# A change to a kernel

A Trainium2 kernel in raw Bass. Each change is traced through the code before it is run; then its result is given, and at the end why.

## The inputs

From the reference program:

~~~python
D_MODEL = 1024
BATCH = 1
SEQ = 1024
DEPTH = 1
D_MIX = D_MODEL
CONV_WIDTH = D_MIX // 2
CONV_K = 3
RWKV_WIDTH = D_MIX - CONV_WIDTH
RWKV_HEAD = 64
RWKV_HEADS = RWKV_WIDTH // RWKV_HEAD
LORA_DECAY = 64
LORA_ICLR = 64
LORA_GATE = 128
RWKV_COLS = 3 * RWKV_WIDTH + LORA_DECAY + LORA_ICLR + LORA_GATE
IN_COLS = 3 * CONV_WIDTH + RWKV_COLS
N_EXPERTS = 32
TOP_K = 4
D_FF = D_MODEL
SWIGLU_LIMIT = 7.0
SWIGLU_ALPHA = 1.702
EXPERT_BLOCK = 128
RMS_EPS = 1e-5
GN_EPS = 64e-5
kernel_name = "hybrid_shortconv_rwkv7_moe_block"
_drawn_inputs = setup_inputs
def setup_inputs(seed: int = 0) -> dict:
    key = jax.random.key(seed)
    ks = jax.random.split(key, 26)
    f32 = jnp.float32
    L, D, H, N = DEPTH, D_MODEL, RWKV_HEADS, RWKV_HEAD
    def nrm(k, shape, scale):
        return jax.random.normal(k, shape, f32) * scale
    return {
        "x": nrm(ks[0], (BATCH, SEQ, D), 1.0),
        "norm_mix_w": 1.0 + nrm(ks[1], (L, D), 0.02),
        "w_in": nrm(ks[2], (L, D, IN_COLS), D ** -0.5),
        "conv_w": nrm(ks[3], (L, CONV_K, CONV_WIDTH), CONV_K ** -0.5),
        "mu_shift": jax.random.uniform(ks[4], (L, RWKV_COLS), f32, 0.0, 1.0),
        "w0": jax.random.uniform(ks[5], (L, RWKV_WIDTH), f32, -6.0, 1.0),
        "w_decay_up": nrm(ks[6], (L, LORA_DECAY, RWKV_WIDTH), 0.1),
        "a0": nrm(ks[7], (L, RWKV_WIDTH), 0.3),
        "w_iclr_up": nrm(ks[8], (L, LORA_ICLR, RWKV_WIDTH), 0.1),
        "w_gate_up": nrm(ks[9], (L, LORA_GATE, RWKV_WIDTH), LORA_GATE ** -0.5),
        "k_k": 0.85 + nrm(ks[10], (L, RWKV_WIDTH), 0.05),
        "k_a": 1.0 + nrm(ks[11], (L, RWKV_WIDTH), 0.05),
        "r_k": nrm(ks[12], (L, H, N), 0.1),
        "ln_x_w": 1.0 + nrm(ks[13], (L, RWKV_WIDTH), 0.02),
        "ln_x_b": nrm(ks[14], (L, RWKV_WIDTH), 0.02),
        "w_out": nrm(ks[15], (L, D_MIX, D), D_MIX ** -0.5),
        "norm_ffn_w": 1.0 + nrm(ks[16], (L, D), 0.02),
        "router_w": nrm(ks[17], (L, D, N_EXPERTS), D ** -0.5),
        "router_b": nrm(ks[18], (L, N_EXPERTS), 0.01),
        "gu_w": nrm(ks[19], (L, N_EXPERTS, D, 2 * D_FF), D ** -0.5),
        "gu_b": nrm(ks[20], (L, N_EXPERTS, 2 * D_FF), 0.01),
        "dn_w": nrm(ks[21], (L, N_EXPERTS, D_FF, D), D_FF ** -0.5),
        "dn_b": nrm(ks[22], (L, N_EXPERTS, D), 0.01),
        "norm_final_w": 1.0 + nrm(ks[23], (D,), 0.02),
    }
def setup_inputs(seed=0):
    import zlib
    import numpy as np
    out = dict(_drawn_inputs(seed))
    spreads = {}
    factors = {'ln_x_b': 3.048, 'gu_b': 8.0, 'dn_b': 8.0, 'norm_final_w': 2.907}
    for name, (base, spread) in spreads.items():
        noise = np.random.default_rng([zlib.crc32(name.encode()), seed]).standard_normal(out[name].shape)
        drawn = base * np.exp(spread * noise) if base else spread * noise
        out[name] = __import__('jax').numpy.asarray(drawn.astype(out[name].dtype))
    for name, factor in factors.items():
        out[name] = (out[name] * factor).astype(out[name].dtype)
    return out
~~~

## The kernel

This version passes the check below. Parts that the changes do not touch are left out, as marked.

~~~python
import concourse.bass as bass
from concourse import mybir
from contextlib import ExitStack
import math
import numpy as np
FP = mybir.dt.float32
I32 = mybir.dt.int32
ALU = mybir.AluOpType
ACT = mybir.ActivationFunctionType
AX = mybir.AxisListType
P = 128
T = 1024
D = 1024
KT = D // P
TT = T // P
HALF = 512
CONV = 512
RW = 512
RT = RW // P
N = 64
L = 64
NCH = T // L
LORA = 64
E = 32
TOPK = 4
F = 1024
C = 160
REST = C - P
SIZES = [P, 144, C]
PIECES = P // REST
PW = D // PIECES
ENTRY = 2 + 2 * PIECES
FETCH_BLOCK = 256
ROUNDS = -(-T // C)
LIST = ROUNDS * C
TRASH = C
RMS_EPS = 1e-5
GN_EPS = 64e-5
KAPPA = math.exp(-0.5)
LIMIT = 7.0
ALPHA = 1.702
LEVELS = [2, 4, 8, 16, 32]
MU, W0, A0, KKW, KAW, RKW, LNW, LNB, CVW = 0, 14, 18, 22, 26, 30, 34, 38, 42
NWM = 54
NPRM = NWM + KT
K_ID, K_ONES2, K_MG, K_ID2, K_M1, K_ME, K_M1T = 0, 128, 256, 384, 448, 512, 832
K_MIX = 896
K_TRI, K_ALL, K_EXP = K_MIX, K_MIX + 128, K_MIX + 256
K_POS, K_TOK, K_PIECE = K_MIX + 288, K_MIX + 288 + 2 * P, K_MIX + 288 + 2 * P + 2 * TT
NCONST = K_PIECE + 1
def constants():
# ... lines 52 to 61 left out
    def off(b, row, col):
        return (row // b % 2 == 1) & (col // b == row // b - 1)
    c[:, K_M1:K_M1 + L] = off(1, pl, t)
    for n, b in enumerate(LEVELS):
# ... lines 66 to 75 left out
    c[:, K_PIECE:K_PIECE + 1] = PIECES * 2 * T + p // REST
    return c
def entries(row):
    v = np.zeros(row.shape + (ENTRY,), np.int32)
    v[..., 0] = row
    for g in range(PIECES):
        v[..., 2 + 2 * g] = PIECES * row + g
    return v
class Chain:
    def __init__(self, eng, sem, base=0):
        self.eng, self.sem, self.base, self.n = eng, sem, base, 0
    def link(self, ins):
        self.n += 1
        ins.then_inc(self.sem, 1)
        self.eng.wait_ge(self.sem, self.base + self.n)
def build(nc, x, w_in_t, prm_d, lora_d, wgate_d, normw_d, w_out, router_w, router_b, gub_d, gu_w, dn_w,
          dn_b, consts_d, list0_d, entry_d, out, conv_d, bonus_d, xn_d, acc_d, list_d):
    ctx = ExitStack()
    with ctx:
        def sem(name):
            return ctx.enter_context(nc.semaphore(name))
        def sb(name, shape, dt=FP):
            return ctx.enter_context(nc.sbuf_tensor(name, shape, dt))
        arena = sb("arena", [P, 196 * 256])
        def at(kb, *shape):
            n = math.prod(shape)
            o = int(kb * 256)
            v = arena[:, o:o + n]
            if len(shape) == 2:
                v = v.rearrange("p (a b) -> p a b", b=shape[1])
            elif len(shape) == 3:
                v = v.rearrange("p (a b c) -> p a b c", b=shape[1], c=shape[2])
            elif len(shape) == 4:
                v = v.rearrange("p (a b c d) -> p a b c d", b=shape[1], c=shape[2], d=shape[3])
            return v
        ps = ctx.enter_context(nc.psum_tensor("ps", [P, 8, HALF], FP))
        cst = sb("cst", [P, K_MIX])
        prm = sb("prm_sb", [P, NPRM])
        omka = sb("omka", [P, RT])
        stat = sb("stat", [P, 3, TT])
        cL = sb("cL", [P, RT, NCH])
        ident = cst[:, K_ID:K_ID + P]
        ones2 = cst[:, K_ONES2:K_ONES2 + P]
# ... lines 119 to 121 left out
        AR = at(0, RT, NCH, 2, L)
        BK = at(32, RT, NCH, 2, L)
        V = at(64, RT, T)
# ... lines 125 to 134 left out
        lora = at(189, RW)
        sdg = at(192, T)
        YF = at(96, RT, T)
        CB = 28
        ARc, BKc, BKs = ([at(128 + CB * s + o, RT, 2, L) for s in range(2)] for o in (0, 2, 4))
        MTs, TTst, UTs = ([at(128 + CB * s + o, RT, L) for s in range(2)] for o in (6, 8, 10))
        Gm, = ([at(128 + CB * s + o, 2 * RT, 2 * L) for s in range(2)] for o in (14,))
        BKt, SAV = ([at(128 + CB * s + o, 2 * RT, L) for s in range(2)] for o in (18, 20))
        Vc, Tst, Est, NVs = ([at(128 + CB * s + o, RT, L) for s in range(2)] for o in (22, 23, 24, 25))
        MAt = [at(128 + CB * s + 26, 2, RT, L) for s in range(2)]
        St = [at(184 + s, RT, L) for s in range(2)]
        Sc = at(186, RT, L)
        mixT = at(128, 2 * RT, T)
        bonus_in = at(112, RT, T)
        gn_sq, gn_sd = ([at(64 + 8 * s + o, T) for s in range(2)] for o in (0, 4))
        wgate = at(167, RW)
        centre = sb("centre", [P, P])
        woA, woB = at(80, RT, D), at(176, RT, D)
        h_sb = at(96, TT, D)
        xres = [at(64 + 4 * s, D) for s in range(2)]
        sqj2 = at(72, D)
        xn2 = [at(76, D), at(172, D)]
        xn2T = [at(160 + 4 * s, KT, P) for s in range(2)]
        nw2 = at(168, D)
        rw = at(192, KT, E)
        lg, rk = at(193, E), at(193.125, E)
        hots = [at(193.5 + s * 0.125, E) for s in range(2)]
        prod4 = at(195, TOPK, E)
        hot4 = [at(194 + s * 0.5, TOPK, E) for s in range(2)]
        rb = at(193.875, E)
        cst2 = sb("cst2", [P, NCONST - K_MIX])
        tri, ones, iexp, ipos, itok, ipiece = (cst2[:, a - K_MIX:b - K_MIX] for a, b in (
            (K_TRI, K_ALL), (K_ALL, K_EXP), (K_EXP, K_POS), (K_POS, K_TOK), (K_TOK, K_PIECE), (K_PIECE, NCONST)))
        sel = at(56, TT, 2 * P)
        eoff = sb("eoff", [P, E])
        seen = sb("seen", [P, E])
        topv = sb("topv", [P, TT, 8])
        topi = sb("topi", [P, 8], mybir.dt.uint32)
        topf = sb("topf", [P, TOPK])
        gates = sb("gates", [P, TT, TOPK])
        small = sb("small", [P, 8])
        gneps = sb("gneps", [P, 1])
        spare = sb("spare", [P, 1])
        gsum = sb("gsum", [P, TT])
        slot_f = sb("slot_f", [P, TOPK])
        slot_i = sb("slot_i", [P, TT, TOPK], I32)
        entry = sb("entry", [P, TT, TOPK, ENTRY], I32)
        flags = sb("flags", [P, 8], I32)
        size_f = at(194, ROUNDS, E)
        left = at(193.75, E)
        size_i = sb("size_i", [P, ROUNDS, E + 1], I32)
        stat2 = sb("stat2", [P, 3, TT])
        stat3 = sb("stat3", [P, 3, TT])
        wslot = [at(o, KT, HALF) for o in (0, 16, 32, 64, 80, 96)]
        xg = at(48, D)
        xg2 = at(52, PW)
        xT = at(136, KT, C)
        actT = at(144, KT, C)
        dnb, dnb2 = at(152, D), at(156, PW)
        Yt = at(160, D)
        Y2 = at(164, PW)
        gub = at(168, E * 2 * KT)
        gub1 = at(170, E * 2 * KT)
        gt, lt, sgm = ([at(172 + 2 * k + s, C) for s in range(2)] for k in range(3))
        idx_g = sb("idx_g", [P, 2], I32)
        idx_g2 = sb("idx_g2", [P, 2], I32)
        idx_s = sb("idx_s", [P, 2], I32)
        idx_s2 = sb("idx_s2", [P, 2], I32)
        hf = at(0, TT, D)
        fin = at(32, TT, D)
        nw3 = at(186, D)
        sqj3 = at(68, D)
        GROUP = 2
        GROUPS = TT // GROUP
        s_x = [sem(f"x_then_sums_in{g}") for g in range(4)]
        s_par = sem("params_in")
        s_sq = sem("squares")
        s_ms = sem("mean_square")
        s_rt = sem("root")
        s_xn = sem("x_normalised")
        s_tr = sem("x_transposed")
        s_te = sem("xT_evacuated_act")
        s_tv = sem("xT_evacuated_dve")
        s_w = [sem(f"w_in{k}") for k in range(3)]
        s_pj = sem("projected")
        s_pc = sem("praw_copied")
        s_pu = sem("praw_used")
        s_lo = sem("lora_acts")
        s_pm = sem("prep_products")
        s_sg = sem("sigmoids")
        s_cu = sem("cumulated")
        s_ex = sem("exps")
        s_kk = sem("kk_ready")
        s_sk = sem("kk_squared")
        s_nr = sem("norms")
        s_td = sem("tile_done")
        s_rk = sem("rk_ready")
        s_bu = sem("bonus_made")
        s_bo = [sem(f"bonus_out{k}") for k in range(2)]
        s_dv = sem("dve_step")
        s_ccp = sem("cc_copied")
# ... lines 236 to 282 left out
        CODE_SHIFT = 32
        SHARED = 6
        NR = 2 + 3 * RT
        def decay_products(i):
            return 8 * i - 2 if i else 0
        def iclr_products(i):
            return 8 * i + 2 if i else 2
        def norm_products(i):
            return 8 * i + 4
        def bonus_products(i):
            return 8 * i + 8 if i < RT - 1 else 8 * i + 6
        def weights_of(e, u):
            src = gu_w[bass.ds(4 * e + u, 1)] if u < 4 else dn_w[bass.ds(2 * e + u - 4, 1)]
            return src.rearrange("a p k n -> (a p) k n")
        def rounds(eng, body):
            body(0)
            eng.wait_ge(s_flag, 1)
            with eng.Fori(1, ROUNDS) as r:
                need = eng.value_load(flags[0:1, bass.ds(r, 1)], min_val=0, max_val=1)
                with eng.If(need > 0):
                    body(r)
        block = ctx.enter_context(nc.Block())
        def ring_pair(n):
            return 2 * (n % 3)
        @block.sync
        def _(sp):
# ... lines 309 to 319 left out
            for j in range(3):
                sp.wait_ge(s_pj, 2 * (NR + j - 2))
                sp.dma_start(win[:, (NR + j) % 3, :], w_in_t[NR + j]).then_inc(s_wcv[j], 16)
            with sp.Fori(1, RT) as i:
                for j in range(3):
                    sp.wait_ge(s_pcv, 6 * i + 2 * j - 4)
                    sp.dma_start(win[:, (NR + j) % 3, :],
                                 w_in_t[bass.ds(NR + 3 * i + j, 1)].rearrange("a p n -> (a p) n")
                                 ).then_inc(s_wcv[j], 16)
            sp.wait_ge(s_z, 2)
            def stage_bkv(c, s):
                sp.dma_start(BKc[s], BK[:, :, bass.ds(c, 1), :, :].rearrange("p r c k t -> p (r c) k t")
                             ).then_inc(s_st[s], 16)
                sp.dma_start(Vc[s], V[:, :, bass.ds(c * L, L)]).then_inc(s_st[s], 16)
            def stage_ar(c, s):
                sp.dma_start(ARc[s], AR[:, :, bass.ds(c, 1), :, :].rearrange("p r c k t -> p (r c) k t")
                             ).then_inc(s_st[s], 16)
            for s in range(2):
# ... lines 338 to 344 left out
            sp.dma_start(woA, w_out[0:RW, :].rearrange("(k p) n -> p k n", p=P)).then_inc(s_wo, 16)
            with sp.Fori(0, NCH // 2 - 1) as it:
                for s in range(2):
                    sp.wait_ge(s_bs, 2 * it + s + 1)
# ... lines 349 to 379 left out
            def bias_in(e):
                row = dn_b[e:e + 1, :] if isinstance(e, int) else dn_b[bass.ds(e, 1), :]
                sp.dma_start(dnb, row.to_broadcast([P, D])).then_inc(s_db, 16)
                for g in range(PIECES):
                    sp.dma_start(dnb2[g * REST:(g + 1) * REST, :],
                                 row[:, g * PW:(g + 1) * PW].to_broadcast([REST, PW])).then_inc(s_db, 16)
# ... lines 386 to 395 left out
            def expert_weights(lo, r):
                with sp.Fori(lo, E) as e:
                    for u in range(6):
                        n = r * E + e
                        if u < 4:
                            sp.wait_ge(s_gu, 8 * n + 2 * u - 6)
                        else:
                            sp.wait_ge(s_dn, 3 * n)
                        sp.dma_start(wslot[u], weights_of(e, u)).then_inc(s_wt[u], 16)
                    sp.wait_ge(s_ye, 3 * n + 6)
                    bias_in(e)
            rounds(sp, lambda r: expert_weights(1 if isinstance(r, int) else 0, r))
            sp.wait_ge(s_md, 1)
            for g in range(GROUPS):
# ... lines 410 to 418 left out
        def _(pool):
# ... lines 420 to 429 left out
            for k in range(2):
                pool.wait_ge(s_bo[k], 16 * RT // 2)
            with pool.Fori(0, RT) as i:
                pool.wait_ge(s_cd, 2 * i + 3)
                pool.dma_start(conv_d[bass.ds(i, 1)].rearrange("a p n -> (a p) n"), conv_st[:, 0, :]).then_inc(s_cvo, 16)
                pool.wait_ge(s_cvo, 16 * i + 16)
                pool.sem_inc(s_cvr, 1)
            pool.wait_ge(s_z, 2)
            bd1 = cst[:, K_M1T:K_M1T + L].unsqueeze(1).to_broadcast([P, RT, L])
            i2 = cst[:, K_ID2:K_ID2 + L].unsqueeze(1).to_broadcast([P, RT, L])
            with pool.Fori(0, NCH // 2) as it:
                for s in range(2):
                    pool.wait_ge(s_mt, 2 * it + s + 1)
# ... lines 443 to 457 left out
            def slots_out(t):
                pool.wait_ge(s_slot, t + 1)
                for k in range(TOPK):
                    pool.indirect_dma_start(list_d, bass.IndirectOffsetOnAxis(ap=slot_i[:, t, k:k + 1], axis=0),
                                            entry[:, t, k, :], None).then_inc(s_ls, 16)
            def list_in(e, r, big, little, sem_in):
                o = e * LIST + r * C
                pool.dma_start(big[:, :], list_d[bass.ds(o, P), 0:2]).then_inc(sem_in, 16)
                pool.dma_start(little[:, :], list_d[bass.ds(o + P, REST), 2:ENTRY].rearrange("j (g c) -> g j c", c=2)
                               ).then_inc(sem_in, 16)
            def gather(e, r, m):
                pool.wait_ge(s_gx, 32 * m)
                pool.sem_inc(s_pool_apart, 1)
                list_in(e, r, idx_g, idx_g2, s_ig)
                pool.wait_ge(s_ig, 32 * m)
                pool.wait_ge(s_xt, 3 * m)
                gather_listed()
            def gather_listed():
                pool.sem_inc(s_pool_apart, 1)
                pool.indirect_dma_start(xg, None, xn_d, bass.IndirectOffsetOnAxis(ap=idx_g[:, 0:1], axis=0),
                                        bounds_check=T - 1, oob_is_err=False).then_inc(s_gx, 16)
                pool.indirect_dma_start(xg2, None, xn_pieces, bass.IndirectOffsetOnAxis(ap=idx_g2[:, 0:1], axis=0),
                                        bounds_check=PIECES * T - 1, oob_is_err=False).then_inc(s_gx, 16)
            def rows_out(e, r, free):
# ... lines 482 to 489 left out
                pool.sem_inc(s_pool_apart, 1)
                pool.indirect_dma_start(acc_d, bass.IndirectOffsetOnAxis(ap=idx_s[:, 0:1], axis=0), Yt, None,
                                        compute_op=ALU.add).then_inc(s_sc, 16)
                pool.indirect_dma_start(acc_pieces, bass.IndirectOffsetOnAxis(ap=idx_s2[:, 0:1], axis=0), Y2, None,
                                        compute_op=ALU.add).then_inc(s_sc, 16)
            def expert_rows(r):
                if isinstance(r, int):
                    for t in range(TT - 2):
                        slots_out(t)
# ... lines 499 to 506 left out
                    rows_out(0, r, True)
                    with pool.Fori(1, E) as e:
                        rows_out(e, r, False)
                else:
                    gather(0, r, r * (E + 1))
                    with pool.Fori(0, E) as e:
                        rows_out(e, r, False)
                    pool.wait_ge(s_sc, 32 * (r * E + E))
# ... lines 515 to 518 left out
        def _(act):
            def root_of(g):
                act.wait_ge(s_ms, g + 1)
                nc.scalar.activation(stat[:, 1, 2 * g:2 * g + 2], stat[:, 1, 2 * g:2 * g + 2], ACT.Sqrt).then_inc(s_rt, 1)
            def evacuate_act(t):
                act.wait_ge(s_tr, 2 * t + 1)
                for k in range(4):
                    last = nc.scalar.activation(xnT[:, k, t * P:(t + 1) * P],
                                                ps[:, 4 + 2 * (t % 2), k * P:(k + 1) * P], ACT.Copy,
                                                scale=prm[:, NWM + k:NWM + k + 1])
                last.then_inc(s_te, 1)
# ... lines 530 to 540 left out
            def copy_raw(n):
                for h in range(2):
                    act.wait_ge(s_pj, 2 * n + h + 1 if n >= 2 else 2 * h + n + 1)
                    if h == 0 and n >= 2:
                        act.wait_ge(s_pu, n - 1)
                    nc.scalar.copy(praw[:, n % 2, 1 + h * HALF:1 + (h + 1) * HALF],
                                   ps[:, ring_pair(n) + h, :]).then_inc(s_pc, 1)
# ... lines 548 to 553 left out
            def norm_root(i):
                for h in range(2):
                    act.wait_ge(s_pm, norm_products(i) + h + 1)
                    nc.scalar.activation(W8[:, h * HALF:(h + 1) * HALF], ps[:, 6 + h, :], ACT.Sqrt).then_inc(s_nr, 1)
# ... lines 558 to 583 left out
            norm_root(RT - 1)
            with act.Fori(0, RT) as i:
                for h in range(2):
                    act.wait_ge(s_pcv, 6 * i + h + 1)
# ... lines 588 to 593 left out
            act.wait_ge(s_z, 2)
            with act.Fori(0, NCH // 2) as it:
                for s in range(2):
                    b = 4 * s
# ... lines 598 to 623 left out
                for s in range(2):
# ... lines 625 to 627 left out
                    act.wait_ge(s_y[s], it + 2)
                    nc.scalar.copy(YF[:, :, bass.ds((2 * it + s) * L, L)],
                                   ps[:, 4 * s + 1, 0:RT * L].rearrange("p (r i) -> p r i", i=L)).then_inc(s_yc[s], 1)
            def square(i):
                for h in range(2):
                    act.wait_ge(s_cn, 2 * i + h + 1)
                    nc.scalar.activation(gn_sq[i % 2][:, h * HALF:(h + 1) * HALF], ps[:, 2 * (i % 2) + h, :],
                                         ACT.Square).then_inc(s_ysq, 1)
# ... lines 636 to 671 left out
            def copy_xT(m):
                for q in range(2):
                    act.wait_ge(s_xt, 3 * m + q + 1)
                    nc.scalar.copy(xT[:, 4 * q:4 * q + 4, 0:P], ps[:, 4 + q, :].rearrange("p (k c) -> p k c", c=P)
                                   ).then_inc(s_xe, 1)
                act.wait_ge(s_xt, 3 * m + 3)
                nc.scalar.copy(xT.rearrange("p (g k) c -> p k g c", k=2)[:, :, :, P:C],
                               ps[:, 7, 0:2 * P].rearrange("p (k g j) -> p k g j", k=2, g=PIECES)).then_inc(s_xe, 1)
            def expert_act(r):
                copy_xT(r * (E + 1))
                with act.Fori(0, E) as e:
                    n = r * E + e
                    for f in range(KT):
# ... lines 685 to 705 left out
        def _(dve):
            ch = Chain(dve, s_dv)
            nwm = prm[:, NWM:NWM + KT]
            def evacuate_dve(t):
                dve.wait_ge(s_tr, 2 * t + 2)
                src = ps[:, 4 + 2 * (t % 2):6 + 2 * (t % 2), :].rearrange("p b (k t) -> p (b k) t", t=P)
                k = 0 if t % 2 else 4
                nc.vector.tensor_tensor(xnT[:, k:KT, t * P:(t + 1) * P], src[:, k:KT, :],
                                        nwm[:, k:KT].unsqueeze(2).to_broadcast([P, KT - k, P]), ALU.mult
                                        ).then_inc(s_tv, 1)
# ... lines 716 to 734 left out
            def shift(n, dst, wait=None):
                dve.wait_ge(s_pc, 2 * n + 2)
                if n == 0:
                    dve.wait_ge(s_pz, 1)
                now, past = praw[:, n % 2, 1:1 + T], praw[:, n % 2, 0:T]
                ch.link(nc.vector.tensor_tensor(W6, past, now, ALU.subtract))
                mu = {0: 12, 1: 13}.get(n, (n - 2) % 3 * RT + (n - 2) // 3)
                nc.vector.scalar_tensor_tensor(out=dst, in0=W6, scalar=prm[:, MU + mu:MU + mu + 1], in1=now,
                                               op0=ALU.mult, op1=ALU.add).then_inc(s_pu, 1)
                dve.wait_ge(s_pu, n + 1)
            shift(0, tdwa)
            shift(1, sdg)
            def bonus_product(i):
                dve.wait_ge(s_pm, bonus_products(i) + 2)
                if i >= 2:
                    dve.wait_ge(s_bo[i % 2], 16 * (i // 2))
                nc.vector.tensor_tensor(bonus_st[:, i % 2, 0:HALF], ps[:, 6, :], V[:, i, 0:HALF], ALU.mult)
                nc.vector.tensor_tensor(bonus_st[:, i % 2, HALF:T], ps[:, 7, :], V[:, i, HALF:T],
                                        ALU.mult).then_inc(s_bu, 1)
# ... lines 754 to 791 left out
            ch.link(nc.vector.memset(u_cv[:, 0:2], 0.0))
            with dve.Fori(0, RT) as i:
                cc = Chain(dve, s_cds, i * 3)
                w = [prm[:, bass.ds(CVW + i * 3 + j, 1)] for j in range(3)]
                for h in range(2):
                    dve.wait_ge(s_ccp, 2 * i + h + 2)
# ... lines 798 to 821 left out
            i2 = cst[:, K_ID2:K_ID2 + L].unsqueeze(1).to_broadcast([P, RT, L])
            with dve.Fori(0, NCH // 2) as it:
                cc = Chain(dve, s_cst, it * 2)
                for s in range(2):
                    b = 4 * s
                    dve.wait_ge(s_st[s], 48 * it + 48)
                    if s == 0:
                        dve.wait_ge(s_s[1], it + 1)
                    decay = cL[:, :, bass.ds(2 * it + s, 1)].unsqueeze(3).to_broadcast([P, RT, 1, 2 * L])
                    def scale_bk():
                        nc.vector.tensor_tensor(BKs[s].rearrange("p r k t -> p r (k t)").unsqueeze(2),
                                                BKc[s].rearrange("p r k t -> p r (k t)").unsqueeze(2),
                                                decay, ALU.mult).then_inc(s_bs, 1)
# ... lines 835 to 845 left out
                    nc.vector.tensor_tensor(Tst[s], Tst[s], i2, ALU.add).then_inc(s_t[s], 1)
                for l in range(len(LEVELS)):
                    me = cst[:, K_ME + l * L:K_ME + (l + 1) * L].unsqueeze(1).to_broadcast([P, RT, L])
                    for s in range(2):
# ... lines 850 to 853 left out
                    for s in range(2):
                        b = 4 * s
                        if l < 4:
                            dve.wait_ge(s_pe_f[s], 4 * it + l + 1)
                            dve.wait_ge(s_t[s], 5 * it + l + 1)
                            nc.vector.tensor_tensor(Tst[s], ps[:, b + 2, 0:RT * L].rearrange("p (r i) -> p r i", i=L),
                                                    Tst[s], ALU.add).then_inc(s_t[s], 1)
                        dve.wait_ge(s_pe_ft[s], 5 * it + l + 1)
                        if l:
                            dve.wait_ge(s_tt[s], 5 * it + l)
                        else:
                            dve.wait_ge(s_tt0[s], 2 * it + 2)
                        nc.vector.tensor_tensor(TTst[s], ps[:, b + 1, 0:RT * L].rearrange("p (r i) -> p r i", i=L),
                                                TTst[s], ALU.add).then_inc(s_tt[s], 1)
                for s in range(2):
                    b = 4 * s
                    if s == 0:
                        dve.wait_ge(s_s[1], it + 1)
                    else:
                        dve.wait_ge(s_s[0], it + 2)
                    decay = cL[:, :, bass.ds(2 * it + s, 1)].to_broadcast([P, RT, L])
                    nc.vector.tensor_tensor(Sc, St[s], decay, ALU.mult).then_inc(s_zv, 1)
                    dve.wait_ge(s_sa, 2 * it + s + 1)
                    aq = ps[:, b + 2, 0:RT * L].rearrange("p (r i) -> p r i", i=L)
                    sv = SAV[s].rearrange("p (r h) i -> p r h i", h=2)
                    nc.vector.tensor_copy(sv[lo, :, 0, :], aq[lo]).then_inc(s_sac, 1)
                    dve.wait_ge(s_zv, 2 * it + s + 2)
                    dve.wait_ge(s_sn, 2 * it + s + 1)
                    if s == 1:
                        dve.wait_ge(s_y[0], it + 2)
                    else:
                        dve.wait_ge(s_y[1], it + 1)
                    nc.vector.tensor_tensor(St[1 - s], ps[:, b + 3, 0:RT * L].rearrange("p (r i) -> p r i", i=L),
                                            Sc, ALU.add).then_inc(s_s[s], 1)
            dve.wait_ge(s_pi, 16 * (RT + 2))
            for i in range(RT):
                y = mixT[:, RT + i, :]
                dve.wait_ge(s_sd, i + 1)
                for h in range(2):
                    w = slice(h * HALF, (h + 1) * HALF)
                    last = nc.vector.scalar_tensor_tensor(out=y[:, w], in0=ps[:, 2 * (i % 2) + h, :],
                                                          scalar=prm[:, LNW + i:LNW + i + 1], in1=gn_sd[i % 2][:, w],
                                                          op0=ALU.mult, op1=ALU.mult)
                last.then_inc(s_nm, 1)
                dve.wait_ge(s_nm, i + 1)
                ch.link(nc.vector.scalar_tensor_tensor(out=y, in0=y, scalar=prm[:, LNB + i:LNB + i + 1],
                                                       in1=bonus_in[:, i, :], op0=ALU.add, op1=ALU.add))
                dve.wait_ge(s_gp, 2 * i + 2)
                nc.vector.tensor_tensor(y[:, 0:HALF], y[:, 0:HALF], ps[:, 6, :], ALU.mult)
                nc.vector.tensor_tensor(y[:, HALF:T], y[:, HALF:T], ps[:, 7, :], ALU.mult).then_inc(s_mix, 1)
            dve.wait_ge(s_wo, 16 * (RT + 4))
            nc.vector.memset(size_i[:, :, 0:1], 0)
            nc.vector.tensor_scalar(seen[:, :], iexp, float(LIST), None, ALU.mult)
            ch.link(nc.vector.tensor_scalar(eoff[:, :], iexp, float(LIST), None, ALU.mult))
            def residual(t):
                dve.wait_ge(s_xr[t % 2], 16 * (t // 2 + 1))
                dve.wait_ge(s_op, 2 * t + 2)
                b = 2 * (t % 2)
                nc.vector.tensor_tensor(h_sb[:, t, 0:HALF], ps[:, b, :], xres[t % 2][:, 0:HALF], ALU.add)
                nc.vector.tensor_tensor(h_sb[:, t, HALF:D], ps[:, b + 1, :], xres[t % 2][:, HALF:D],
                                        ALU.add).then_inc(s_h, 1)
            def list_slots(u):
                one_hot = hot4[u % 2]
                dve.wait_ge(s_g4, u + 1)
                ch.link(nc.vector.reciprocal(gsum[:, u:u + 1], gsum[:, u:u + 1]))
                ch.link(nc.vector.tensor_scalar(gates[:, u, :], gates[:, u, :], gsum[:, u:u + 1], None, ALU.mult))
                nc.vector.tensor_copy(entry[:, u, :, :].rearrange("p k (c two) -> p k c two", two=2)[:, :, :, 1].bitcast(FP),
                                      gates[:, u, :].unsqueeze(2).to_broadcast([P, TOPK, PIECES + 1]))
                dve.wait_ge(s_rank, u + 1)
                ch.link(nc.vector.tensor_tensor(rk, ps[:, 7, 0:E], seen[:, :], ALU.add))
                nc.vector.tensor_scalar(sel[:, u, :], ipos, rk[:, 0:1], hots[u % 2][:, 0:1], ALU.is_equal, ALU.mult)
                nc.vector.tensor_tensor(seen[:, :], ps[:, 7, E:2 * E], seen[:, :], ALU.add).then_inc(s_rku, 1)
                ch.link(nc.vector.tensor_tensor(prod4, one_hot, rk.unsqueeze(1).to_broadcast([P, TOPK, E]), ALU.mult))
                ch.link(nc.vector.reduce_sum(slot_f[:, :], prod4, AX.X))
                nc.vector.tensor_copy(slot_i[:, u, :], slot_f[:, :]).then_inc(s_slot, 1)
            for t in range(TT + 2):
                if t < TT:
                    residual(t)
                if t >= 2:
                    list_slots(t - 2)
                if t < TT:
                    dve.wait_ge(s_sq2, t + 1)
                    nc.vector.tensor_scalar(stat2[:, 1, t:t + 1], stat2[:, 0, t:t + 1], 1.0 / D, RMS_EPS,
                                            ALU.mult, ALU.add).then_inc(s_ms2, 1)
                    dve.wait_ge(s_rt2, t + 1)
                    ch.link(nc.vector.reciprocal(stat2[:, 2, t:t + 1], stat2[:, 1, t:t + 1]))
                    if t == 0:
                        dve.wait_ge(s_mi, 3 * 16)
                    if t >= 2:
                        dve.wait_ge(s_xw[t % 2], 16 * (t // 2))
                        dve.wait_ge(s_t2, 2 * t - 2)
                    nc.vector.scalar_tensor_tensor(out=xn2[t % 2], in0=h_sb[:, t, :], scalar=stat2[:, 2, t:t + 1],
                                                   in1=nw2, op0=ALU.mult, op1=ALU.mult).then_inc(s_xn2, 1)
                if 1 <= t <= TT:
                    u = t - 1
                    one_hot, chosen = hot4[u % 2], hots[u % 2]
                    dve.wait_ge(s_lg, u + 1)
                    nc.vector.tensor_tensor(lg, ps[:, 6, 0:E], rb, ALU.add).then_inc(s_lgu, 1)
                    dve.wait_ge(s_lgu, u + 1)
                    ch.link(nc.vector.max(topv[:, u, :], lg))
                    ch.link(nc.vector.max_index(topi[:, :], topv[:, u, :], lg))
                    ch.link(nc.vector.tensor_copy(topf[:, :], topi[:, 0:TOPK]))
# ... lines 956 to 965 left out
            nc.vector.tensor_scalar(flags[:, :], iexp[:, 0:8], float(C), small[:, 1:2], ALU.mult, ALU.is_lt
                                    ).then_inc(s_flag, 1)
            for r in range(ROUNDS):
                ch.link(nc.vector.tensor_scalar(left, seen[:, :], float(-r * C), None, ALU.add))
                ch.link(nc.vector.tensor_scalar(size_f[:, r, :], left, float(SIZES[0]), 1.0, ALU.is_gt, ALU.add))
                for z in SIZES[1:-1]:
                    ch.link(nc.vector.scalar_tensor_tensor(out=size_f[:, r, :], in0=left, scalar=float(z),
                                                           in1=size_f[:, r, :], op0=ALU.is_gt, op1=ALU.add))
            nc.vector.tensor_copy(size_i[:, :, 1:E + 1], size_f).then_inc(s_sz, 1)
            dve.wait_ge(s_mi, 4 * 16)
            ch.link(nc.vector.tensor_scalar(gub1, gub, 1.0, None, ALU.add))
            def expert_dve(r):
                with dve.Fori(0, E) as e:
                    n = r * E + e
                    for f in range(KT):
                        b = f % 2
                        dve.wait_ge(s_gu, 8 * n + f + 1)
                        nc.vector.tensor_scalar(gt[b], ps[:, b, 0:C], gub[:, bass.ds(e * 16 + 2 * f, 1)], LIMIT,
                                                ALU.add, ALU.min).then_inc(s_g1, 1)
                        nc.vector.tensor_scalar(lt[b], ps[:, b, C:2 * C], gub1[:, bass.ds(e * 16 + 2 * f + 1, 1)],
                                                LIMIT + 1, ALU.add, ALU.min).then_inc(s_gd, 1)
                        dve.wait_ge(s_gd, 8 * n + KT + f + 1)
# ... lines 988 to 1013 left out
        def _(pe):
            for _ in range(CODE_SHIFT):
                pe.sem_inc(s_pe_apart, 1)
            def project(slot, bank, h):
                for kt in range(KT):
                    last = nc.tensor.matmul(ps[:, bank + h, :], win[:, slot, kt * P:(kt + 1) * P],
                                            xnT[:, kt, h * HALF:(h + 1) * HALF], start=kt == 0, stop=kt == KT - 1)
                return last
            def tile(n, between=None):
                pe.wait_ge(s_w[n % 3], 16 * (n // 3 + 1))
                for h in range(2):
                    if n >= 3:
                        pe.wait_ge(s_pc, 2 * (n - 3) + h + 1)
                    project(n % 3, ring_pair(n), h).then_inc(s_pj, 1)
                    if h == 0 and between is not None:
                        between()
            def bonus(i):
                pe.wait_ge(s_rk, i + 1)
                if i + 1 < RT:
                    pe.wait_ge(s_sg, 4 * (i + 1) + 2)
                else:
                    pe.wait_ge(s_nr, 2 * RT)
                for h in range(2):
                    nc.tensor.matmul(ps[:, 6 + h, :], ones2, W8[:, h * HALF:(h + 1) * HALF],
                                     start=True, stop=True).then_inc(s_pm, 1)
            def transpose_x(t):
                pe.wait_ge(s_xn, t + 1)
                for g in range(2):
                    if t >= 2:
                        pe.wait_ge(s_te, t // 2)
                        pe.wait_ge(s_tv, t - 1)
                    for k in range(4):
                        kt = 4 * g + k
                        last = nc.tensor.matmul(ps[:, 4 + 2 * (t % 2) + g, k * P:(k + 1) * P],
                                                xs[:, t, kt * P:(kt + 1) * P], diag[t % 2], start=True, stop=True)
                    last.then_inc(s_tr, 1)
            def first_half(n):
                pe.wait_ge(s_te, TT // 4)
                pe.wait_ge(s_tv, TT // 2)
                pe.wait_ge(s_w[n], 16)
                project(n, ring_pair(n), 0).then_inc(s_pj, 1)
# ... lines 1055 to 1065 left out
            def norm(i):
                pe.wait_ge(s_sk, i + 1)
                for h in range(2):
                    pe.wait_ge(s_sg, 4 * i + 2 + h + 1)
                    nc.tensor.matmul(ps[:, 6 + h, :], ones2, W8[:, h * HALF:(h + 1) * HALF],
                                     start=True, stop=True).then_inc(s_pm, 1)
            for i in range(RT):
                n = 2 + 3 * i
                tile(n, (lambda: norm(i - 1)) if i else None)
                pe.wait_ge(s_lo, 1)
                for h in range(2):
                    if i:
                        pe.wait_ge(s_nr, 2 * i + h - 1)
                    nc.tensor.matmul(ps[:, 6 + h, :], lora[0:LORA, i * P:(i + 1) * P],
                                     tdwa[0:LORA, h * HALF:(h + 1) * HALF], start=True, stop=True).then_inc(s_pm, 1)
                tile(n + 1, (lambda: bonus(i - 1)) if i else None)
                if i:
                    pe.wait_ge(s_bu, i)
# ... lines 1084 to 1088 left out
            def conv_tile(i, j):
                pe.wait_ge(s_wcv[j], 16 * i + 16)
                for h in range(2):
                    if j == 0:
                        pe.wait_ge(s_ccp, 2 * i + 1)
                        pe.wait_ge(s_pc, 2 * NR)
                    elif j == 1:
                        pe.wait_ge(s_u, 2 * i + 1)
                    else:
                        pe.wait_ge(s_cd, 2 * i + 1)
                    project((NR + j) % 3, ring_pair(NR + j), h).then_inc(s_pcv, 1)
# ... lines 1100 to 1103 left out
            conv_tile(0, 2)
            with pe.Fori(1, RT) as i:
                for j in range(3):
                    conv_tile(i, j)
# ... lines 1108 to 1111 left out
            pe.wait_ge(s_bu, RT)
            with pe.Fori(0, NCH // 2) as it:
                for s in range(2):
                    b = 4 * s
# ... lines 1116 to 1135 left out
                    last.then_inc(s_m, 1)
                for l in range(len(LEVELS)):
                    for s in range(2):
                        b = 4 * s
# ... lines 1140 to 1167 left out
                    for s in range(2):
                        b = 4 * s
                        if l == 0:
                            pe.wait_ge(s_tt0[s], 2 * it + 2)
                        else:
                            pe.wait_ge(s_tt[s], 5 * it + l)
                        pe.wait_ge(s_e[s], 5 * it + l + 1)
# ... lines 1175 to 1196 left out
                for s in range(2):
# ... lines 1198 to 1200 left out
                    if s == 0:
                        pe.wait_ge(s_s[1], it + 1)
                    else:
                        pe.wait_ge(s_s[0], it + 2)
                    pe.sem_inc(s_pe_apart, 1)
# ... lines 1206 to 1227 left out
            def centred(i):
                if i >= 2:
                    pe.wait_ge(s_nm, i - 1)
                for h in range(2):
                    nc.tensor.matmul(ps[:, 2 * (i % 2) + h, :], centre[:, :], YF[:, i, h * HALF:(h + 1) * HALF],
                                     start=True, stop=True).then_inc(s_cn, 1)
            centred(0)
            centred(1)
            def variance(i):
                for h in range(2):
                    if i:
                        pe.wait_ge(s_va, 2 * i)
                    pe.wait_ge(s_ysq, 2 * i + h + 1)
                    nc.tensor.matmul(ps[:, 4 + h, :], ones2, gn_sq[i % 2][:, h * HALF:(h + 1) * HALF],
                                     start=True, stop=True).then_inc(s_vp, 1)
            def gate_of(i):
                if i:
                    pe.wait_ge(s_mix, i)
                for h in range(2):
                    nc.tensor.matmul(ps[:, 6 + h, :], wgate[:, i * P:(i + 1) * P], sdg[:, h * HALF:(h + 1) * HALF],
                                     start=True, stop=True).then_inc(s_gp, 1)
# ... lines 1249 to 1257 left out
            def out_project(t, h):
                if t >= 2:
                    pe.wait_ge(s_h, t - 1)
                for k in range(2 * RT):
                    wo = (woA, woB)[k // RT]
                    last = nc.tensor.matmul(ps[:, 2 * (t % 2) + h, :], mixT[:, k, t * P:(t + 1) * P],
                                            wo[:, k % RT, h * HALF:(h + 1) * HALF], start=k == 0,
                                            stop=k == 2 * RT - 1)
                last.then_inc(s_op, 1)
            def first_list(u):
                pe.wait_ge(s_rku, u + 1)
                for k in range(2):
                    last = nc.tensor.matmul(ps[:, k, 0:1], sel[:, u, k * P:(k + 1) * P], itok[:, 2 * u + k:2 * u + k + 1],
                                            start=u == 0, stop=u == TT - 1)
                return last
            for t in range(TT + 2):
                u = t - 1
                if t < TT:
                    out_project(t, 0)
                elif t == TT:
                    pe.wait_ge(s_h, TT - 1)
                    for v in range(TT - 2):
                        first_list(v)
                else:
                    first_list(TT - 2)
                if 0 <= u < TT:
# ... lines 1284 to 1311 left out
            first_list(TT - 1).then_inc(s_rank, 1)
            def gate_up(n, m, size):
                for f in range(KT):
                    u = f // 2
                    if f % 2 == 0:
                        pe.wait_ge(s_wt[u], 16 * n + 16)
                    if f >= 2:
                        pe.wait_ge(s_gd, 8 * n + KT + f - 1)
                    for k in range(2):
                        for kt in range(KT - SHARED if f == KT - 1 and k else KT):
                            if f == 0 and k == 0 and kt in (0, 4):
                                pe.wait_ge(s_xe, 3 * m + (2 if kt == 0 and size == P else 3))
                            o = (f % 2 * 2 + k) * P
                            last = nc.tensor.matmul(ps[:, f % 2, k * C:k * C + size],
                                                    wslot[u][:, kt, o:o + P], xT[:, kt, 0:size],
                                                    start=kt == 0, stop=kt == KT - 1, skip_group_check=f == KT - 1)
                    if f < KT - 1:
                        last.then_inc(s_gu, 1)
            def gate_up_end():
                for kt in range(KT - SHARED, KT):
                    last = nc.tensor.matmul(ps[:, 1, C:2 * C], wslot[3][:, kt, 3 * P:4 * P], xT[:, kt, :],
                                            start=False, stop=kt == KT - 1, skip_group_check=True)
                last.then_inc(s_gu, 1)
            def down_half(n, h):
                pe.wait_ge(s_wt[4 + h], 16 * n + 16)
                pe.wait_ge(s_ye, 3 * n + 4 + 2 * h)
                for ft in range(KT):
                    if h == 0 and ft in (0, KT - 1):
                        pe.wait_ge(s_act, 8 * n + KT + (KT if ft else KT - 1))
                    last = nc.tensor.matmul(ps[:, 2 + h, :], actT[:, ft, 0:P], wslot[4 + h][:, ft, :],
                                            start=ft == 0, stop=ft == KT - 1)
                last.then_inc(s_dn, 1)
            def down_rest(n):
                pe.wait_ge(s_wt[5], 16 * n + 16)
                pe.wait_ge(s_ye, 3 * n + 5)
                for ft in range(KT):
                    for g in range(PIECES):
                        last = nc.tensor.matmul(ps[g * REST:(g + 1) * REST, 6, 0:PW], actT[:, ft, P:C],
                                                wslot[4 + g // 2][:, ft, g % 2 * PW:(g % 2 + 1) * PW],
                                                start=ft == 0, stop=ft == KT - 1, skip_group_check=True)
                last.then_inc(s_dn, 1)
            def transpose_tokens(m):
                pe.wait_ge(s_gx, 32 * m + 32)
                for kt in range(KT):
                    last = nc.tensor.transpose(ps[:, 4 + kt // 4, kt % 4 * P:(kt % 4 + 1) * P], xg[:, kt * P:(kt + 1) * P],
                                               ident)
                    if kt % 4 == 3:
                        last.then_inc(s_xt, 1)
                for k in range(2):
                    last = nc.tensor.transpose(ps[:, 7, k * P:(k + 1) * P], xg2[:, k * P:(k + 1) * P], ident)
                last.then_inc(s_xt, 1)
            def expert_pe(r):
                with pe.Fori(0, E + 1) as turn:
                    n, m = r * E + turn - 1, r * (E + 1) + turn
                    need = pe.value_load(size_i[0:1, r, bass.ds(turn, 1)] if isinstance(r, int) else
                                         size_i[0:1, bass.ds(r, 1), bass.ds(turn, 1)], min_val=0, max_val=len(SIZES))
                    for z in reversed(range(len(SIZES))):
                        with pe.If(need == z + 1):
                            gate_up(n, m, SIZES[z])
                    with pe.If(need > 0):
                        gate_up_end()
                        down_half(n, 0)
                    transpose_tokens(m)
                    with pe.If(need > 1):
                        down_rest(n)
                    with pe.If(need == 1):
                        pe.wait_ge(s_ye, 3 * n + 5)
                        nc.tensor.matmul(ps[0:REST, 6, 0:REST], actT[:, 0, P:C], ident[:, 0:REST], start=True, stop=True
                                         ).then_inc(s_dn, 1)
                    with pe.If(need > 0):
                        down_half(n, 1)
                    pe.wait_ge(s_sz, 1)
                pe.wait_ge(s_xe, 3 * (r + 1) * (E + 1) + 3)
            pe.addr_align(FETCH_BLOCK, offset=20, max_nops=0)
            rounds(pe, expert_pe)
IN_TILES = ([3072, 3200] + [1536 + k * 512 + i * P for i in range(4) for k in range(3)]
            + [[512, 1024, 0][k] + i * P for i in range(4) for k in range(3)])
def kernel(**a):
    import concourse.bacc as _bacc
    from concourse.bass_utils import run_bass_kernel_spmd as _run
    a = {k: np.asarray(v) for k, v in a.items()}
    nc = _bacc.Bacc("TRN2", target_bir_lowering=False, num_devices=1)
    def cols(v):
        return v.reshape(-1, P).T
    conv = a["conv_w"][0].reshape(3, RT, P).transpose(2, 1, 0).reshape(P, 12)
    prm = np.ascontiguousarray(np.concatenate(
        [cols(a["mu_shift"][0]), cols(a["w0"][0]), cols(a["a0"][0]), cols(a["k_k"][0]), cols(a["k_a"][0]),
         cols(a["r_k"][0].reshape(-1)), cols(a["ln_x_w"][0]), cols(a["ln_x_b"][0]), conv,
         cols(a["norm_mix_w"][0])], axis=1))
    w_in = a["w_in"][0]
    w_in_t = np.stack([w_in[:, o:o + P].reshape(KT, P, P).transpose(1, 0, 2).reshape(P, KT * P) for o in IN_TILES])
    rep = lambda v: np.ascontiguousarray(np.broadcast_to(v, (P, v.shape[-1])))
    arrays = {
        "x": a["x"][0],
        "w_in_t": w_in_t,
        "prm": prm,
        "lora": np.concatenate([a["w_decay_up"][0], a["w_iclr_up"][0]]),
        "wgate": a["w_gate_up"][0],
        "normw": np.stack([rep(a["norm_ffn_w"][0]), rep(a["norm_final_w"])]),
        "w_out": a["w_out"][0],
        "router_w": a["router_w"][0],
        "router_b": rep(a["router_b"][0]),
        "gub": np.ascontiguousarray(a["gu_b"][0].reshape(E, KT, P, 2).transpose(2, 0, 1, 3).reshape(P, E * 2 * KT)),
        "gu_w": a["gu_w"][0].reshape(E, KT, P, 4, 2, P, 2).transpose(0, 3, 2, 1, 4, 6, 5).reshape(E * 4, P, KT, HALF),
        "dn_w": a["dn_w"][0].reshape(E, KT, P, 2, HALF).transpose(0, 3, 2, 1, 4).reshape(E * 2, P, KT, HALF),
        "dn_b": a["dn_b"][0],
        "consts": constants(),
        "list0": entries(T + np.arange((E + 1) * LIST) % LIST % C),
        "entry0": np.repeat(entries(np.arange(TT)[None, :] * P + np.arange(P)[:, None])[:, :, None, :], TOPK, axis=2),
    }
    arrays = {k: np.ascontiguousarray(v) for k, v in arrays.items()}
    args = [nc.dram_tensor(n, v.shape, mybir.dt.from_np(v.dtype), kind="ExternalInput").ap()
            for n, v in arrays.items()]
    out = nc.dram_tensor("out", (T, D), FP, kind="ExternalOutput").ap()
    scratch = [("conv_s", (RT, P, T), FP), ("bonus_s", (RT, P, T), FP), ("xn_s", (T, D), FP),
               ("sum_s", (T + TRASH, D), FP), ("list_s", ((E + 1) * LIST, ENTRY), I32)]
    args.append(out)
    args += [nc.dram_tensor(n, s, d, kind="Internal").ap() for n, s, d in scratch]
    build(nc, *args)
    r = _run(nc, [arrays], core_ids=[0])
    return r.results[0]["out"].reshape(1, T, D)
~~~

## The check

Each version is built for the chip and then run in the instruction-level simulator with its race detector on. The run must end, and the outputs must be finite and agree with the reference within bounds. A version can fail by a data race, a semaphore race, a deadlock, NaN or inf, wrong values, a read of memory that it has not written, or a refusal by the build. The simulator fills memory that was never written with NaN and refuses most reads of bytes that still belong to an earlier tile. The race detector takes semaphore waits and drains, with what follows from them, as order. Queue order serves between TensorE's matmuls and transposes, except in the row-tile case below; on another engine it does not order a compute instruction's write after an earlier compute instruction's read, whatever the distance. It also counts as data races, when nothing orders them, two engines on one PSUM bank and 32-partition quadrant, reads included; two matmuls from different row tiles of one tiling mode into one bank and quadrant; and two Pool instructions in which different Q7 cores both read or both write the same 16 partitions, the cores being counted from each operand's start partition. A wait on an engine's compute instruction covers its earlier compute instructions. Most reads of SBUF or PSUM bytes last written under another tensor's name are refused, padding included.

## Change 1, to the kernel above

~~~diff
--- before.py
+++ after.py
@@ -182,7 +182,7 @@
         flags = sb("flags", [P, 8], I32)
         size_f = at(194, ROUNDS, E)
         left = at(193.75, E)
-        size_i = sb("size_i", [P, ROUNDS, E + 1], I32)
+        size_i = sb("size_i", [P, ROUNDS, E + 2], I32)
         stat2 = sb("stat2", [P, 3, TT])
         stat3 = sb("stat3", [P, 3, TT])
         wslot = [at(o, KT, HALF) for o in (0, 16, 32, 64, 80, 96)]
@@ -1361,26 +1361,30 @@
                     last = nc.tensor.transpose(ps[:, 7, k * P:(k + 1) * P], xg2[:, k * P:(k + 1) * P], ident)
                 last.then_inc(s_xt, 1)
             def expert_pe(r):
+                def size_at(e):
+                    return pe.value_load(size_i[0:1, r, bass.ds(e, 1)] if isinstance(r, int) else
+                                         size_i[0:1, bass.ds(r, 1), bass.ds(e, 1)], min_val=0, max_val=len(SIZES))
                 with pe.Fori(0, E + 1) as turn:
                     n, m = r * E + turn - 1, r * (E + 1) + turn
-                    need = pe.value_load(size_i[0:1, r, bass.ds(turn, 1)] if isinstance(r, int) else
-                                         size_i[0:1, bass.ds(r, 1), bass.ds(turn, 1)], min_val=0, max_val=len(SIZES))
-                    for z in reversed(range(len(SIZES))):
-                        with pe.If(need == z + 1):
-                            gate_up(n, m, SIZES[z])
-                    with pe.If(need > 0):
-                        gate_up_end()
+                    with pe.If(turn > 0):
                         down_half(n, 0)
+                    size = size_at(turn)
                     transpose_tokens(m)
-                    with pe.If(need > 1):
+                    with pe.If(size > 1):
                         down_rest(n)
-                    with pe.If(need == 1):
+                    with pe.If(size == 1):
                         pe.wait_ge(s_ye, 3 * n + 5)
                         nc.tensor.matmul(ps[0:REST, 6, 0:REST], actT[:, 0, P:C], ident[:, 0:REST], start=True, stop=True
                                          ).then_inc(s_dn, 1)
-                    with pe.If(need > 0):
+                    with pe.If(turn > 0):
                         down_half(n, 1)
                     pe.wait_ge(s_sz, 1)
+                    need = size_at(turn + 1)
+                    for z in reversed(range(len(SIZES))):
+                        with pe.If(need == z + 1):
+                            gate_up(n + 1, m + 1, SIZES[z])
+                    with pe.If(need > 0):
+                        gate_up_end()
                 pe.wait_ge(s_xe, 3 * (r + 1) * (E + 1) + 3)
             pe.addr_align(FETCH_BLOCK, offset=20, max_nops=0)
             rounds(pe, expert_pe)
~~~

### Trace

Step 1. The hunks.
- Hunk 1: `size_i` grows from `[P, ROUNDS, E + 1]` to `[P, ROUNDS, E + 2]` int32. With ROUNDS = ceil(1024/160) = 7 and E = 32 it goes from 7×33 to 7×34 elements per partition, 28 bytes more.
- Hunk 2a: a helper `size_at(e)` loads `size_i[0, r, e]` on TensorE.
- Hunk 2b: the block of `gate_up` and `gate_up_end` moves from the head of a turn to its tail, with arguments `n + 1, m + 1`. It is guarded by `need = size_at(turn + 1)`.
- Hunk 2c: `down_half` is guarded by `turn > 0`, and `down_rest` and the small matmul by `size = size_at(turn)`. PSUM banks 0 to 7 and semaphores s_gu, s_dn, s_xt, s_xe, s_gd, s_ye, s_act, s_wt and s_sz keep their sites.

Step 2. Is the order of TensorE work altered? Before, turn 0 had `need` = 0 and ran only `transpose_tokens(0)` and `pe.wait_ge(s_sz, 1)`. Turn 1 ran gate_up(0, 1), the end, down_half(0, 0), transpose_tokens(1), the rest, and down_half(0, 1). After the change, turn 0 runs transpose_tokens(0), the s_sz wait, then gate_up(0, 1) and its end. Turn 1 begins with down_half(0, 0), then transpose_tokens(1), then down_rest or the small matmul, then down_half(0, 1), then gate_up(1, 2). The queue receives the same sequence. The software rotation moves only the loop edge.

Step 3. Do the arguments agree? At turn 0, n = -1 and m = 0, so the moved call is gate_up(0, 1). It waits `s_xe` at 3·1+2 = 5 or 6, as the old turn 1 did with m = 1. At turn 16, n = 15 and m = 16, and the call is gate_up(16, 17), where the old turn 17 had n = 16 and m = 17. For s_xe this implies a base of 3 before copy_xT(0), set in a line left out, and the closing wait `3 * (r + 1) * (E + 1) + 3` uses the same base: 33 token copies give 99, and 102 is awaited. Nothing moves in these counts. Weights follow n: `s_wt[u]` at 16·0 + 16 for expert 0, unchanged.

Step 4. Are the guards equivalent? `size_f` is made as `is_gt` plus 1.0, then more comparisons are added, so each real size lies between 1 and 3. Hence `turn > 0` equals the old `need > 0` for columns 1 to 32. Column 0 holds 0 by `nc.vector.memset(size_i[:, :, 0:1], 0)`, so at turn 0 neither `size > 1` nor `size == 1` holds and no call with n = -1 runs. The increments of s_dn therefore stay three per expert.

Step 5. Is the first load ordered after its writer? `size_at(0)` at turn 0 comes before the s_sz wait. The memset of column 0 precedes many later DVE instructions, among them the one in `list_slots` that increments `s_rku`. `first_list` waits on `s_rku`, and a wait on a later DVE instruction covers the earlier ones. The loads of columns 1 to 32 come after `pe.wait_ge(s_sz, 1)`, which `nc.vector.tensor_copy(size_i[:, :, 1:E + 1], size_f).then_inc(s_sz, 1)` meets. At turn 0 `size_at(1)` follows that wait on the same queue, and `size_at(1)` at turn 1 is later still. These loads are ordered.

Step 6. Which columns do the loads reach? `turn` runs from 0 to E = 32. `size_at(turn)` touches 0 to 32. `size_at(turn + 1)` touches 1 to 33. For index 33 the widened shape gives a legal address, so there is no slice overflow. The question is who writes column 33.

Step 7. The printed writers of `size_i` are the memset over `0:1` and the copy over `1:E + 1`, that is 1 to 32. The copy's source `size_f` is `at(194, ROUNDS, E)` with 32 columns and cannot cover more. Column 33 did not exist before this change, and the diff adds no DVE line for it. An omitted line could reach it only through a whole-tensor slice, which would make the one-column memset pointless. On the printed lines, `size_i[0, r, 33]` has no writer under any name, since `size_i` is its own SBUF tensor.

Step 8. Following turn 32 of round 0, which always runs because `rounds` calls `body(0)` unconditionally. Here n = 31 and m = 32. down_half(31, 0), transpose_tokens(32), the rest and down_half(31, 1) run normally. The s_sz wait has long been met. Then `need = size_at(33)` loads four bytes never written, which the simulator holds as its NaN fill. The load declares `max_val=len(SIZES)` = 3, and a NaN fill read as int32 is no value in 0 to 3. No branch protects this load: the `If` tests come after it.

Step 9. If the load itself were let through, what follows? For a positive pattern above 3 none of `need == z + 1` matches, but `need > 0` holds and `gate_up_end` runs 6 extra matmuls of wslot[3] into bank 1 with an extra s_gu increment. For a negative pattern nothing would run and the loop would end. For 1 to 3, gate_up(32, 33) would wait `s_wt[0]` at 16·32 + 16 = 528, while SP has issued 32 loads in round 0, worth 512. All these are later than the read in step 8.

Step 10. The remaining places. `size_i` grows by 28 bytes, so no space sum is needed. The `If(turn > 0)` conditions are on a loop register. PSUM: banks 4, 5 and 7 are still rewritten by transpose_tokens in the same place relative to down_half and gate_up. In the original, the waits that protect them sat on the same neighbours (`s_gx` inside the function, `s_xe` inside gate_up). No new pairing across engines is formed. Parts of expert_act and expert_dve are left out, but their counts are fed by the same increments.

Step 11. Weighing. The rotation is faithful up to turn 31. The certain fault, on every schedule and in the always-executed round, is the prefetch at the last turn: it reads column E + 1, which the wider tensor provides and nobody fills. The extra `gate_up_end`, or a hang on s_wt, can only come after that load. The forecast is a refused read of memory never written.

Verdict before the run: it reads memory that it has not written, or goes out of bounds (chance of passing: 3 in 100).

### Result

The version read memory that it had not written, or went out of bounds.

~~~text
RuntimeError: Attempt to read data for sbuf tensor size_i (id: 28) accessed memory that's uninitialized
~~~

## Trying a fix

Steps 7 and 8 found this fault: the uninitialized read of size_i is `size_at(turn + 1)` at turn 32, which loads column 33. A repair must put zero there in every round, ordered before s_sz, so that no gate_up follows the last expert.

~~~diff
--- before.py
+++ after.py
@@ -904,4 +904,5 @@
             dve.wait_ge(s_wo, 16 * (RT + 4))
             nc.vector.memset(size_i[:, :, 0:1], 0)
+            nc.vector.memset(size_i[:, :, E + 1:E + 2], 0)
             nc.vector.tensor_scalar(seen[:, :], iexp, float(LIST), None, ALU.mult)
             ch.link(nc.vector.tensor_scalar(eoff[:, :], iexp, float(LIST), None, ALU.mult))
~~~

The second memset fills column 33 for all seven rounds. It precedes the tensor_copy that increments s_sz, and TensorE waits on s_sz before `size_at(turn + 1)`, so the load is ordered and reads 0. No branch then matches at turn 32, and s_gu keeps its count. The memset touches no other column and adds no increment or space. A second fault in the rotated order is possible but unlikely, since the matmul sequence is unchanged. Chance of passing: 90 in 100.

The patched version passed the check.

The run confirms that zero in column 33 removes the uninitialized read and that no further fault shows; the patched version was not run on a chip. The patch cures the fault: the memset stands before the copy that meets `s_sz`, so the load is ordered after it. It adds no wait and gives up nothing of the rotation. Clearing the whole of `size_i` in the existing memset would serve as well. The try's "must put zero there" is too strict: a repair that keeps the load of column 33 from running at turn 32 would also remove the fault.

## Why change 1 failed

The deciding rule is the check's: most reads of memory never written are refused. A load into a register is such a read, whatever the branches after it do with the value. Before the change the highest index was `turn` at its last value, column 32, which the copy from `size_f` fills; no load looked past the last expert.

A chip would be exposed too (not run). By the code, a stale positive word makes `need > 0` run `gate_up_end` with an extra `s_gu` increment, and a word of 1 to 3 also calls `gate_up` for an expert past the last. The outcome depends on what that word holds.

The trace in hindsight. Steps 6 to 8 decided it. The result bears out step 7 on the omitted lines: had one of them filled column 33, the load would have passed. Its "only through a whole-tensor slice" is too narrow, since an open-ended slice that starts at a later column would reach column 33 too.

Step 4 says "then more comparisons are added"; `SIZES[1:-1]` is `[144]`, so just one is added. Its range of 1 to 3 is right.

The other numbers recount: 7×1×4 = 28 bytes, 3·33 = 99 and 102 awaited, 6 matmuls in `gate_up_end`, 16·32 + 16 = 528.

Step 3's base of 3 for `s_xe` rests on left-out lines, as does the count of 32 weight loads in step 9, and step 10 takes `expert_act` and `expert_dve` on trust. The patched version passed with all of these in place. Step 9's consequences were not run.

To carry over. When a loop is rotated so that its tail prefetches the entry for `turn + 1`, evaluate the index at the last turn and find the instruction that writes that entry; widening the tensor makes the access legal but fills nothing.
